# A change to a kernel

A Trainium2 kernel in raw Bass. Each change is traced through the code before it is run; then its result is given, and at the end why.

## The inputs

From the reference program:

~~~python
D_MODEL = 1024
BATCH = 1
SEQ = 512
DEPTH = 1
CHUNK = 64
N_LEFT_CHUNKS = 8
BAND = (N_LEFT_CHUNKS + 1) * CHUNK
A_HEADS = 8
A_HEAD_DIM = 64
A_WIDTH = A_HEADS * A_HEAD_DIM
REL_CLIP = 256
B_HEADS = 8
B_HEAD_DIM = 64
B_WIDTH = B_HEADS * B_HEAD_DIM
IDX_HEADS = 8
IDX_DIM = 32
TOPK_MAX = 256
Q_BLOCK = 128
ROPE_THETA = 500000.0
ROT_DIM_B = B_HEAD_DIM // 4
ROT_DIM_IDX = IDX_DIM // 4
EPS = 1e-6
NEG = -1e30
SPLIT_SIZES = (
    A_WIDTH, A_WIDTH, A_WIDTH, A_WIDTH,
    B_WIDTH, B_HEAD_DIM, B_HEAD_DIM, B_WIDTH,
    IDX_HEADS * IDX_DIM, IDX_DIM, IDX_HEADS,
    D_MODEL, D_MODEL,
)
IN_WIDTH = sum(SPLIT_SIZES)
DEPTH_2 = 2
N_MIXERS = 2
N_A_LAYERS = (DEPTH_2 + 1) // 2
N_B_LAYERS = DEPTH_2 // 2
HG_HEADS = 6
HG_KDIM = 128
HG_VDIM = 128
HG_CHUNK = 64
HG_F = HG_HEADS * HG_KDIM
HG_V = HG_HEADS * HG_VDIM
MLA_HEADS = 6
MLA_Q_LORA = 384
MLA_KV_LORA = 256
MLA_NOPE = 128
MLA_ROPE = 64
MLA_QK = MLA_NOPE + MLA_ROPE
MLA_VDIM = 128
ROPE_THETA_2 = 10000.0
MIX_W = 768
def setup_inputs(seed=0):
    out = dict(first_inputs(seed))
    for name, value in second_inputs(seed + 1).items():
        if name != "x":
            out[name + "_2"] = value
    return out
def setup_inputs(seed=0):
    import zlib
    import numpy as np
    out = dict(_drawn_inputs(seed))
    spreads = {}
    factors = {'norm_gain': 3.452,
     'b_merge': 8.0,
     'rel_bias': 5.569,
     'mix_norm_g_2': 3.402,
     'ffn_norm_g_2': 2.84,
     'mem_norm_g_2': 8.0,
     'mem_q_norm_g_2': 8.0,
     'mem_k_norm_g_2': 8.0,
     'conv_b_2': 2.913,
     'hg_lb_logits_2': 2.902,
     'hg_out_norm_g_2': 4.622,
     'mla_qa_norm_g_2': 8.0,
     'mla_kva_norm_g_2': 8.0,
     'mla_q_norm_g_2': 8.0,
     'mla_k_norm_g_2': 8.0}
    for name, (base, spread) in spreads.items():
        noise = np.random.default_rng([zlib.crc32(name.encode()), seed]).standard_normal(out[name].shape)
        drawn = base * np.exp(spread * noise) if base else spread * noise
        out[name] = __import__('jax').numpy.asarray(drawn.astype(out[name].dtype))
    for name, factor in factors.items():
        out[name] = (out[name] * factor).astype(out[name].dtype)
    return out
~~~

## The kernel

This version passes the check below. Parts that the changes do not touch are left out, as marked.

~~~python
import itertools
from contextlib import ExitStack
import numpy as np
import concourse.bass as bass
from concourse import mybir
F32 = mybir.dt.float32
F32R = mybir.dt.float32r
I32 = mybir.dt.int32
I8 = mybir.dt.int8
ALU = mybir.AluOpType
ACT = mybir.ActivationFunctionType
P = 128
TOK = 512
# ... lines 14 to 22 left out
DH = 64
# ... lines 24 to 31 left out
RING = 4
SPLIT = 2
SLAB = 1024
# ... lines 35 to 46 left out
        self.slabs, self.banks, self.kts, self.empties = slabs, banks, kts, empties
        self.done = slabs[-1] + 1
    def bank(self, t=0):
        return PLACE[self.banks[t]]
def plan_stream():
    jobs, emptied, place, before, n, u, at_ = {}, [], [], [], 0, 0, 0
    count = {"act": 0, "dve": 0}
    latest = {}
    def add(name, nslab, nbank, kts, who, among=(0, 1, 2, 3)):
# ... lines 56 to 58 left out
        for _ in range(nbank):
# ... lines 60 to 62 left out
            at_ = at_ % len(among) + 1
# ... lines 64 to 77 left out
    at_ = 0
    for k in range(KD):
        add(f"za{k}", 1, 1, KD, "act", (2, 4))
    at_ = 0
# ... lines 82 to 99 left out
    at_ = 0
# ... lines 101 to 104 left out
    at_ = 0
# ... lines 106 to 114 left out
    assert at_ % 4 == 0
# ... lines 116 to 124 left out
    add("uqr0", 1, 2, 3, "act")
    add("uqr1", 1, 1, 3, "act")
    for k in range(3):
        add(f"uqn{k}", 1, 2, 3, "act")
    at_ = 0
    add("uv0", 1, NT, 2, "act", (3, 2, 0, 1))
    at_ = 0
    add("uv1", 1, NT, 2, "act", (0, 1, 4, 3))
    at_ = 0
    ffn(1)
    return jobs, emptied, place, before, n
JOBS, EMPTIED, PLACE, BEFORE, NSLAB = plan_stream()
NSLAB += SPLIT
HALVED = [1] + list(range(JOBS["mk01"].slabs[0], JOBS["qm00"].slabs[0] + 1)) + [JOBS["wo02"].slabs[0]]
# ... lines 139 to 157 left out
HEADS, GROUPS = plan_heads()
def spread_of(name):
    return HEADS[name][0] - 2 * (name[:2] in ("ho", "kn"))
# ... lines 161 to 166 stand in the diff
KEY_ORDER = [0, 2, 1, 3]
YLSLOT = [0, 6, 2, 3, 4, 5]
LATENT_OUT = [11, 12, 14, 15, 16, 17, 13, 18]
# ... lines 170 to 176 left out
def build(nc, stream, xt_in, memt_in, pars, convp, consts, rope_tabs, toep, masks8, resets, cz_in, pos_in, out):
    with ExitStack() as ctx:
        BASE = 16512
        KB = 1024
        def at(name, shape, kb, dt=F32):
            return nc.alloc_sbuf_tensor_at(name, shape, dt, offset=BASE + int(kb * KB))
        def bank(name):
            return ctx.enter_context(nc.psum_tensor(name, [P, TOK], F32))
        def sem(name):
            return ctx.enter_context(nc.semaphore(name))
# ... lines 187 to 189 left out
        RAW = at("RAW", [P, RING, SLAB], 48)
        WH = at("WH", [P, SPLIT, SLAB], 64, F32R)
        WL = at("WL", [P, SPLIT, SLAB], 72, F32R)
        CONST = at("CONST", [P, 7, P], 80)
        IDENT, ONES, BONES, ROTB, ROTI, ROTM, CHB = (CONST[:, i, :] for i in range(7))
# ... lines 195 to 203 left out
        TMP = at("TMP", [P, 2, TOK], 110)
# ... lines 205 to 209 left out
        A0 = 115
# ... lines 211 to 250 left out
        YH = at("YH", [P, KD, TOK], A0 + 0, F32R)
        YL = at("YL", [P, KD, TOK], A0 + 16, F32R)
        HB = at("HB", [P, HG, TOK], A0 + 0)
# ... lines 254 to 271 left out
        QR = at("QR", [P, 3, TOK], A0 + 32)
# ... lines 273 to 280 left out
            (0, 4), (4, 8), (8, 16), (16, 24), (24, 28), (28, 32), (32, 36), (36, 40)))
        CKH = at("CKH", [P, 2, TOK], A0 + 72, F32R)
        CKL = at("CKL", [P, 2, TOK], A0 + 76, F32R)
        COSM = at("COSM", [P, TOK], A0 + 80)
# ... lines 285 to 290 stand in the diff
        KRH = at("KRH", [P, MLH, TOK], 16, F32R)
        KRL = at("KRL", [P, MLH, TOK], 32, F32R)
        QMS1 = [at(f"QMS1{p}", [P, 2, TOK], kb, F32R) for p, kb in enumerate((28, 44))]
        MKH1 = at("MKH1", [P, 4, MEM], A0 + 62, F32R)
# ... lines 295 to 300 left out
        def keys_and_queries(h, m):
            return bass.AP(tensor=HKQ[:, h, :].tensor, offset=TOK * h,
                           ap=[[2 * HG * TOK, P], [2 * m, TOK // (2 * m)], [HG * TOK + m, 2], [1, m]])
        DBS = ctx.enter_context(nc.psum_tensor("DB", [P, 4, TOK], F32))
        SC = [bank(f"SC{i}") for i in range(2)]
        TB = bank("TB")
        OB = bank("OB")
        DB = [DBS[:, i, :] for i in range(4)] + [TB[:, :]]
        RB = [TB, OB]
        RH = [RS, SB[:, 1, :]]
        LOGIT = (SC[0], SC[1], TB, OB)
        RELU = (SB[:, 0, :], SB[:, 1, :], PB[:, 0, :], PB[:, 1, :])
        SUMS_AT = {"mk": (SC[0], 0), "qm0": (SC[0], 16), "hoa": (TB, 16), "hob": (TB, 32), "hoc": (TB, 40),
# ... lines 314 to 333 left out
        raw_in = [sem(f"raw_in{i}") for i in range(RING)]
        hi_done = sem("hi_done")
        lo_done = sem("lo_done")
# ... lines 337 to 339 left out
        act_emptied = sem("act_emptied")
# ... lines 341 to 367 left out
        lat_ss = sem("lat_ss")
# ... lines 369 to 393 left out
        x_back = sem("x_back")
        squared = sem("squared")
        scaled = sem("scaled")
# ... lines 397 to 402 stand in the diff
        iacc_done = sem("iacc_done")
        qk_done = sem("qk_done")
        bm_done = sem("bm_done")
# ... lines 406 to 430 left out
        hs_sq = sem("hs_sq")
# ... lines 432 to 452 left out
        dve_chain = sem("dve_chain")
        act_chain = sem("act_chain")
        arena_free = sem("arena_free")
        gain_done = sem("gain_done")
# ... lines 457 to 502 left out
        def steps_m(l):
            for p in range(2):
                for i in range(NT):
                    for e in range(2):
# ... lines 507 to 511 left out
                        yield dict(rq=RQM[:, c:c + 1], both=RQM[:, c - e:c - e + 2], qk=qk, w=MEM,
                                   bias=CZ[:, 0:MEM],
                                   v=[MVT[l][:, s, DH * h:DH * h + DH] for s in range(2)],
                                   bank=MOUT[l][p], o=MOUT[l][p][r, P * i:P * i + P], first=(i == 0 and e == 0), last=(i == NT - 1 and e == 1),
                                   kind=f"m{l}", grp=p)
        def steps_l():
            for j in range(0, MLH, 2):
                for i in range(NT):
                    for e in range(2):
# ... lines 521 to 523 left out
                        yield dict(rq=HR[:, GROUPS["qn"][0] % 2, c, :],
# ... lines 525 to 529 left out
                                   bank=OUT2[e], o=OUT2[e][:, P * i:P * i + P], first=(i == 0), last=(i == NT - 1),
# ... lines 531 to 540 left out
        for name, it in (("ab", list(steps_a()) + list(steps_b())), ("m0", list(steps_m(0))),
                         ("lm", list(steps_lm()))):
# ... lines 543 to 560 left out
        def _(sp):
            sp.dma_start(RAW[:, 0, :], stream[0]).then_inc(raw_in[0], 16)
            for k in range(0, KD, 2):
                sp.dma_start(X[:, k, :], xt_in[k]).then_inc(x_in[k], 16)
                if k == 4:
                    sp.dma_start(RAW[:, 1, :], stream[1]).then_inc(raw_in[1], 16)
            sp.dma_start(CONST[:, :, :], consts).then_inc(consts_in, 16)
            for j in range(2, RING):
                sp.dma_start(RAW[:, j, :], stream[j]).then_inc(raw_in[j], 16)
            for i, t in enumerate((COSI, SINI, COSB, SINB)):
# ... lines 571 to 584 stand in the diff
            sp.wait_ge(out_done, 16 * KD)
        @block.gpsimd
        def _(pool):
            def low(j, n):
                s = j % SPLIT
                pool.wait_ge(hi_done, n + 1)
                nc.gpsimd.tensor_tensor(WL[:, s, :], RAW[:, j, :], WH[:, s, :].bitcast(F32),
                                        ALU.subtract).then_inc(lo_done, 1)
            def lows(first, end):
                a, b = -(-first // RING), end // RING
                if b <= a:
                    for n in range(first, end):
                        low(n % RING, n)
                    return
                for n in range(first, a * RING):
                    low(n % RING, n)
                with pool.Fori(a, b) as it:
                    for j in range(RING):
                        low(j, it * RING + j)
                for n in range(b * RING, end):
                    low(n % RING, n)
            def low_in_halves(n):
                a, b = slice(0, SLAB // 2), slice(SLAB // 2, SLAB)
                pool.wait_ge(hi_half, HALVED.index(n) + 1)
                nc.gpsimd.tensor_tensor(WL[:, n % SPLIT, a], RAW[:, n % RING, a], WH[:, n % SPLIT, a].bitcast(F32),
                                        ALU.subtract).then_inc(lo_half, 1)
                pool.wait_ge(hi_done, n + 1)
                nc.gpsimd.tensor_tensor(WL[:, n % SPLIT, b], RAW[:, n % RING, b], WH[:, n % SPLIT, b].bitcast(F32),
                                        ALU.subtract).then_inc(lo_done, 1)
            s0 = JOBS["hg0"].slabs[0]
# ... lines 615 to 624 left out
            n = JOBS["va"].slabs[0] + 1
            lows(2, n)
            for p in range(4):
                query_rest(p)
                if p % 2:
                    low(n % RING, n)
                    n += 1
            pool.wait_ge(vb_turned, 1)
            pool.wait_ge(roped, 4)
            nc.gpsimd.memset(QBT[:, :, :], 0.0).then_inc(turn_clear, 1)
            m = JOBS["qb2"].slabs[0] + 1
# ... lines 636 to 638 left out
            low(m % RING, m)
# ... lines 640 to 642 left out
            lows(m, JOBS["za7"].done + SPLIT)
# ... lines 644 to 689 left out
        def _(pe):
            mm = nc.tensor.matmul
            def wait_empty(u):
                if BEFORE[u] is not None:
                    who, c = EMPTIED[BEFORE[u]]
                    pe.wait_ge(act_emptied if who == "act" else dve_emptied, c)
# ... lines 696 to 698 left out
            def feature_tiles(name, hi, lo, n=TOK, xready=None, inputs=None):
# ... lines 700 to 703 left out
                for k in range(job.kts):
# ... lines 705 to 708 left out
                    elif k % 8 == 0 or sl in HALVED and k % 8 == 4:
                        pe.wait_ge(lo_done, sl + 1)
# ... lines 711 to 723 left out
            def packed_tiles(name, operands, part=None):
# ... lines 725 to 727 left out
                pe.wait_ge(lo_done, sl + 1)
                for a, (hi, lo) in enumerate(operands):
                    wait_empty(job.banks[a])
# ... lines 731 to 745 left out
            def token_tiles(name, hi, lo, n, tiles=NT, xready=None, part=None):
                job = JOBS[name]
                per = job.kts // len(job.slabs)
                for j, sl in enumerate(job.slabs):
                    s = sl % SPLIT
                    for kk in range(per):
# ... lines 752 to 754 left out
                        elif kk == (per // 2 if sl in HALVED else 0):
                            pe.wait_ge(lo_done, sl + 1)
                        if xready is not None:
                            pe.wait_ge(xl_done, xready + k + 1)
                        for t in range(tiles):
                            if k == 0:
                                wait_empty(job.banks[t])
# ... lines 762 to 798 left out
            def attention(seg, banks_read, beside=None, pieces=lambda k: 2 * (k >= 2), third=(), turned=()):
                n, twos, late = len(seg), seg[0][0]["kind"] == "a", seg[0][0]["kind"] == "m1"
                def values_of(pair):
                    pe.wait_ge(pt_done, pair[0]["g"] // 2 + 1)
                    if pair[0]["first"] and pair[1]["left"]:
# ... lines 804 to 806 left out
                    for t in range(nv):
                        for e, s in enumerate(pair):
                            last = mm(s["o"], s["v"][t], pt[:, e, P * t:P * t + P], start=(t == 0), stop=(t == nv - 1))
# ... lines 810 to 812 left out
                for k in range(n + 3 + late):
                    if k < n:
# ... lines 815 to 824 left out
                        if pair[0]["kind"] == "b" and pair[0]["first"]:
# ... lines 826 to 830 left out
                        if pair[0]["kind"] == "l" and pair[0]["first"]:
# ... lines 832 to 834 left out
                        for a, s in ([(a, s) for s in pair for a in parts] if pair[0]["kind"] == "m1" else itertools.product(parts, pair)):
                            last = mm(s["score"][:, 0:s["w"]], *s["qk"][a], start=(a == 0), stop=(a == len(s["qk"]) - 1))
                            if a == len(s["qk"]) - 1:
                                last.then_inc(qk_done, 1)
                    for _ in range(pieces(k) if beside is not None else 0):
                        next(beside, None)
# ... lines 841 to 854 left out
                            pe.wait_ge(nrm_done, s["g"] + 1)
                            for t in range(s["w"] // P):
                                last = nc.tensor.transpose(tb[:, e, P * t:P * t + P], PROB[s["g"] % 4][:, P * t:P * t + P], IDENT)
                        last.then_inc(tr_done, 1)
# ... lines 859 to 866 stand in the diff
                q0, names, m, nt = GROUPS[group]
                bank_, c0 = SUMS_AT[group]
                idxs = HEADS[names[a]][1]
                c = c0 + m * nt * a
                o, idx = bank_[:, c:c + m * nt], idxs[part]
                mat = BONES[:, 0:P:DH] if m == 2 else ONES[:, 0:1]
                sq = (TMP[:, int(names[a][2]) % 2, :] if group[:2] == "ho" else square_at(idx))[:, 0:P * nt]
                pe.wait_ge(hs_sq, idx + 1)
                if group == "qn":
                    o = bank_[:, c0 + 8 * (a // 2) + (a % 2) * (part == 0):c0 + 8 * (a // 2) + 8]
                    mat = BONES[:, 0:P:DH] if part else mat
                    sum_cols(o, sq, mat, part == 1 and a == 0, part == 0 and a == MLH - 1, 2).then_inc(hs_ss, 1)
                else:
                    sum_cols(o, sq, mat, part == 0, part == len(idxs) - 1).then_inc(hs_ss, 1)
            def head_spread(name, bank_=None):
                q = spread_of(name)
                pe.wait_ge(hs_bc, q + 1)
                if name[:2] == "kn":
                    pe.wait_ge(*((gain_done, 1) if name in ("kn0", "kn1") else (hs_done, HEADS[name][0] - 1)))
                group = name[:2] if name[:2] in GROUPS else name[:3] if name[:3] in GROUPS else name
                n = TOK if group[:2] == "ho" else P * GROUPS[group][3]
                src = HB[:, int(name[2]), :] if group[:2] == "ho" else RH[q % 2]
                if group == "mk":
                    c = slice(MEM * (q % 2), MEM * (q % 2) + MEM)
                    bank_, src = (SC[1], OB)[q // 2][:, c], RH[q // 2][:, c]
                spread(bank_ if bank_ is not None else (SC[1], OB)[q % 2], src[:, 0:n]).then_inc(hs_rb, 1)
            pe.wait_ge(zeros_set, 1)
            for _ in range(5):
                mm(OB[:, :], PT[:, 0, 0:P], PT[:, 0, :], start=True, stop=True)
# ... lines 896 to 898 left out
            for k, _ in enumerate(feature_tiles("iq1", xh, xl)):
                if k == 6:
                    norm_sum(0)
                    pe.wait_ge(*emptied("vbiw"))
                    for t in range(NT):
                        last = nc.tensor.transpose(TB[:, 128 * t:128 * t + 72], SQ[0:72, 1, P * t:P * t + P],
# ... lines 905 to 909 left out
            rotate(0, ROTI, IQ[:, 0, :], emptied("iq0"))
            rotate(1, ROTI, IQ[:, 1, :], emptied("iq1"))
            feature_job("qa0", xh, xl)
            rotate(2, ROTI, IK[:, :], emptied("ikb"))
            rotate(3, ROTB, KBT[:, :], emptied("ikb"))
# ... lines 915 to 917 left out
            pe.wait_ge(roped, 4)
            for i in range(1, NT):
                for four in range(IDXH // 4):
                    if n:
                        pe.wait_ge(irelu_done, n)
                    for h in range(4):
                        r = slice(IDXD * h, IDXD * h + IDXD)
                        mm(LOGIT[h][:, 0:P * (i + 1)], IQ[r, four, P * i:P * i + P], IK[r, 0:P * (i + 1)],
# ... lines 926 to 933 left out
            pe.wait_ge(*emptied("ka3", dve_emptied))
            pe.wait_ge(*emptied("va"))
# ... lines 936 to 1025 left out
            def other_tiles(h, first, end):
                pe.wait_ge(lv_cp, 10 * h + (9 if end == 4 else 10))
# ... lines 1028 to 1033 left out
            first, second = (feature_tiles(f"wo0{k}", lambda j: YH[:, WO0[j], :],
                                           lambda j: YL[:, YLSLOT[WO0[j]], :] if WO0[j] < HG else YLM[:, WO0[j] - HG, :],
                                           inputs=output_ready) for k in range(2))
            def output_spread(a):
                pe.wait_ge(*((ho_out, 4), (ho_out, 5), emptied("hg4", dve_emptied), (lv_cp, 59), (lv_cp, 60), (ho_out, 6))[a])
# ... lines 1039 to 1044 left out
            for h in range(HG):
                tiles = GATE_AT.get(h, [1, 2, 3, 4, 5, 7, 7, 8])
                for l in range(10):
                    if l:
                        level(h, l)
                    if h and l == 6:
                        if h == 1:
                            pe.wait_ge(*emptied("hg0", dve_emptied))
# ... lines 1053 to 1086 left out
            def tail(l, hi, lo, ni, inputs, jobs=range(KD)):
                for k in jobs:
                    feature_job(f"wo{l}{k}", hi, lo, inputs=inputs if k == 0 else None)
                feature_job(f"ua{l}_0", xh, xl, inputs=lambda j: emptied(f"wo{l}{j}", dve_emptied))
# ... lines 1091 to 1097 left out
                s0, u0 = ja.slabs[0], ja.banks[0]
                d0 = EMPTIED[u0 - 4][1]
                with pe.Fori(1, FF // 2) as it:
                    for j in range(4):
                        pe.wait_ge(dve_emptied, it * 4 + (d0 + j))
                        pe.wait_ge(lo_done, it * 4 + (s0 + j + 1))
                        s = (s0 + j) % SPLIT
                        for k in range(KD):
                            c = slice(P * k, P * k + P)
                            o = DB[j][:, :]
                            mm(o, WH[:, s, c], xh(k), start=(k == 0), stop=False)
                            mm(o, WH[:, s, c], xl(k), start=False, stop=False)
                            last = mm(o, WL[:, s, c], xh(k), start=False, stop=(k == KD - 1))
                        last.then_inc(slab_used, 1)
                jd = JOBS[f"dn{l}0"]
                s0, u0 = jd.slabs[0], jd.banks[0]
                d0 = EMPTIED[BEFORE[u0]][1]
                with pe.Fori(0, KD // 4) as it:
                    for j in range(4):
                        pe.wait_ge(dve_emptied, it * 4 + (d0 + j))
                        o = DB[j][:, :]
                        for k in range(FF):
                            sl = s0 + 3 * j + k // 8
                            s, c = sl % SPLIT, slice(P * (k % 8), P * (k % 8) + P)
                            if k % 8 == 0:
                                pe.wait_ge(lo_done, it * 12 + (sl + 1))
                            if j == 0:
                                pe.wait_ge(g_done, FF * l + k + 1)
                            mm(o, WH[:, s, c], GH[:, k, :], start=(k == 0), stop=False)
                            mm(o, WH[:, s, c], GL[:, k, :], start=False, stop=False)
                            last = mm(o, WL[:, s, c], GH[:, k, :], start=False, stop=(k == FF - 1))
# ... lines 1129 to 1133 left out
            feature_job("ckv0", xh, xl, inputs=lambda j: emptied(f"dn0{j}", dve_emptied))
# ... lines 1135 to 1140 left out
            pe.wait_ge(kpe_sq, 1)
            sum_cols(SC[0][:, 76:80], PB[:, 2, :], BONES[:, 0:1]).then_inc(kpe_ss, 1)
            for k in range(1, 3):
# ... lines 1144 to 1151 stand in the diff
            cq, ckv = (lambda j: CQH[:, j, :], lambda j: CQL[:, j, :]), (lambda j: CKH[:, j, :], lambda j: CKL[:, j, :])
            pe.wait_ge(*emptied("ckv1", dve_emptied))
            packed_job("ukn0", [ckv] * 4, ukn_part)
            pe.wait_ge(lat_acc, 2)
            sum_cols(OB[:, 8:12], PB[:, 0, :], ONES[:, 0:1]).then_inc(lat_ss, 1)
            packed_job("ukn1", [ckv] * 2)
            for k, _ in enumerate(feature_tiles("qm10", xh, xl)):
# ... lines 1159 to 1165 stand in the diff
            key_sums(3)
            pe.wait_ge(*emptied("cq2", dve_emptied))
# ... lines 1168 to 1190 stand in the diff
                head_sum("qn", k)
            pe.drain().then_inc(arena_free, 1)
            head_sum("qn", 2)
# ... lines 1194 to 1199 left out
            pe.wait_ge(roped, 12)
# ... lines 1201 to 1207 left out
            attention(segments["lm"], [emptied("uv0", t=1)], itertools.chain(values, output),
                      lambda k: {0: 1, 1: 1, n + 1: 2, n + 2: 2, n + 3: 1}.get(k, 0), [(qn_sum, 1), (hs_done, HEADS["kn5"][0] + 1)],
                      [emptied("uv1", t=1)])
# ... lines 1211 to 1214 left out
        def _(act):
            A = nc.scalar.activation
            split_next = [0]
            def high(n, turn=0, turns=0):
                if n >= SPLIT:
                    act.wait_ge(slab_used, turn * turns + (n - SPLIT + 1))
                act.wait_ge(raw_in[n % RING], turn * (16 * turns // RING) + 16 * (n // RING + 1))
                if n in HALVED:
                    A(WH[:, n % SPLIT, 0:SLAB // 2], RAW[:, n % RING, 0:SLAB // 2], ACT.Copy).then_inc(hi_half, 1)
                    A(WH[:, n % SPLIT, SLAB // 2:], RAW[:, n % RING, SLAB // 2:], ACT.Copy).then_inc(hi_done, 1)
                else:
                    A(WH[:, n % SPLIT, :], RAW[:, n % RING, :], ACT.Copy).then_inc(hi_done, 1)
            def split_past(name):
                while split_next[0] < JOBS[name].done + SPLIT:
                    high(split_next[0])
                    split_next[0] += 1
            def split_to(name):
                while split_next[0] <= JOBS[name].slabs[-1]:
                    high(split_next[0])
                    split_next[0] += 1
            def job_ready(name):
                split_past(name)
                act.wait_ge(slab_used, JOBS[name].done)
            def evac(name, dst, func=ACT.Copy, t=0, width=TOK, **kw):
                job_ready(name)
                A(dst, DB[JOBS[name].bank(t)][:, 0:width], func, **kw).then_inc(act_emptied, 1)
            def norm_squares(ni, src, ready, n=TOK, tiles=range(KD)):
                for k in tiles:
# ... lines 1243 to 1245 left out
                    A(SQ[:, k % 2, 0:n] if k else PB[:, 0, 0:n], src(k), ACT.Square).then_inc(sq_done, 1)
# ... lines 1247 to 1264 left out
            def head_square(idx, src, n=TOK):
# ... lines 1266 to 1271 left out
                A(square_at(idx)[:, 0:n], src, ACT.Square).then_inc(hs_sq, 1)
# ... lines 1273 to 1333 left out
            A(SQ[0:72, 1, :], DB[JOBS["vbiw"].bank()][0:72, :], ACT.Copy).then_inc(act_emptied, 1)
# ... lines 1335 to 1352 left out
            last.then_inc(act_emptied, 1)
# ... lines 1354 to 1368 left out
            act.wait_ge(roped, 4)
# ... lines 1370 to 1372 left out
            def first_query_high(p):
                act.wait_ge(dve_emptied, EMPTIED[JOBS[f"qa{p}"].banks[0]][1])
                A(QS[:, 2 * p, :], QA[:, p, :], ACT.Copy).then_inc(qa_high, 1)
            def first_key_high(p):
                act.wait_ge(dve_emptied, EMPTIED[JOBS[f"ka{p}"].banks[0]][1])
                A(key_high(p, 0), KA[:, p, :], ACT.Copy).then_inc(ka_high, 1)
            def rows_to(out, src, done):
                act.dma_start(out.bitcast(F32), src.bitcast(F32)).then_inc(done, 16)
# ... lines 1381 to 1394 left out
            for t in range(NT):
# ... lines 1396 to 1399 left out
                A(VA[:, t, :], DB[JOBS["va"].bank(t)][:, :], ACT.Identity, scale=NR[:, t, :]).then_inc(act_emptied, 1)
# ... lines 1401 to 1416 left out
            act.wait_ge(act_emptied, EMPTIED[JOBS["qb3"].banks[0]][1])
            for h in range(P // DH):
                for to, at_ in ((DH * h, DH * h + 8), (DH * h + 8, DH * h)):
                    act.dma_start(QBT[to:to + 8, :, :], QB[at_:at_ + 8, :, :]).then_inc(qb_turned, 16)
# ... lines 1421 to 1424 left out
            def query_high(p):
                act.wait_ge(roped, 5 + p)
# ... lines 1427 to 1436 left out
            def next_bias(s):
                done, at_ = divmod(s["g"] // 2 - 5, 4)
# ... lines 1439 to 1446 left out
            act.wait_ge(act_emptied, EMPTIED[JOBS["za7"].banks[0]][1])
# ... lines 1448 to 1475 left out
            def memory_values(l):
                job_ready(f"mv{l}")
                for t in range(2):
                    A(MVT[l][:, t, :], DB[JOBS[f"mv{l}"].bank(t)][:, 0:MEM], ACT.Identity, scale=ST[:, 28 + t:29 + t]
                      ).then_inc(act_emptied, 1)
            def memory_squares(l):
                for k in range(2):
                    act.wait_ge(dve_emptied, EMPTIED[JOBS[f"mk{l}{k}"].banks[0]][1])
# ... lines 1484 to 1498 left out
            act.wait_ge(act_emptied, EMPTIED[JOBS["qm01"].banks[0]][1])
            for k in range(2):
                head_square(HEADS[f"qm0{k}"][1][0], QM[:, k, :])
            for k in range(HG):
# ... lines 1503 to 1509 left out
                A(HK[:, k, :], b[:, :], ACT.Sigmoid, scale=-1.0).then_inc(act_emptied, 1)
# ... lines 1511 to 1516 left out
            for k in range(HG):
                if k == 4:
                    split_past("hq0")
                act.wait_ge(act_emptied, EMPTIED[JOBS[f"hf{k}"].banks[0]][1])
                A(HB[:, k, :], HB[:, k, :], ACT.Ln, scale=LBC[:, 30 + k:31 + k], bias=LBC[:, 24 + k:25 + k]).then_inc(hf_ln, 1)
            for k in range(HG):
                split_past(f"hq{k}")
                act.wait_ge(rscaled, HG + k + 1)
                A(HQ[:, k, :], DB[JOBS[f"hq{k}"].bank()], ACT.Silu).then_inc(act_emptied, 1)
            def values(k, tiles=range(NT)):
                for t in tiles:
                    A(HV[:, t, 384 * k:384 * k + 384], DB[JOBS[f"hv{k}"].bank(t)][:, 0:384], ACT.Identity,
                      scale=ST[:, 24 + t:25 + t]).then_inc(act_emptied, 1)
            def next_slab(s):
# ... lines 1531 to 1535 left out
                if s["g"] % 2 and k == 3:
                    act.wait_ge(slab_used, JOBS["hv0"].done)
# ... lines 1538 to 1546 left out
            act.wait_ge(slab_used, JOBS["hv1"].done)
            values(1, (0, 1))
            act.wait_ge(act_emptied, EMPTIED[JOBS["hv1"].banks[1]][1])
# ... lines 1550 to 1558 left out
            def square(use, src):
                if use >= 2:
                    act.wait_ge(hs_ss, HEADS[f"ho{use - 2}"][1][0] + 1)
                A(TMP[:, use % 2, :], src, ACT.Square).then_inc(hs_sq, 1)
# ... lines 1563 to 1603 left out
            def tail(l, ni):
# ... lines 1605 to 1610 left out
                with act.Fori(0, FF // 2) as it:
                    for jj in range(2):
# ... lines 1613 to 1621 left out
                        act.wait_ge(dve_emptied, it * 4 + (EMPTIED[u0 + 2 * jj][1]))
# ... lines 1623 to 1638 left out
            def evacuated(name, t=0):
                act.wait_ge(act_emptied, EMPTIED[JOBS[name].banks[t]][1])
# ... lines 1641 to 1656 left out
            for h in range(3):
                act.wait_ge(ukn_part, h + 1)
                A(KN[:, h, :], DB[JOBS["ukn0"].bank(h)], ACT.Copy).then_inc(act_emptied, 1)
# ... lines 1660 to 1685 left out
            for k in range(3):
# ... lines 1687 to 1689 left out
                A(QR[:, k, :], b[:, :], ACT.Identity, scale=col("qn", 1)).then_inc(act_emptied, 1)
            def rope_high(k):
                act.wait_ge(roped, 10 + k)
                for e, r in enumerate(HALF):
                    A(QRS[2 * k + e][r, :], QR[r, k, :], ACT.Copy).then_inc(qr_high, 1)
# ... lines 1695 to 1715 left out
            def head_values(k):
                act.wait_ge(slab_used, JOBS[f"uv{k}"].done)
                for t in range(NT):
                    A(MV[:, t, 384 * k:384 * k + 384], DB[JOBS[f"uv{k}"].bank(t)][:, 0:384], ACT.Identity,
                      scale=VSCALE[:, t:t + 1]).then_inc(act_emptied, 1)
# ... lines 1721 to 1734 left out
        def _(dve):
# ... lines 1736 to 1753 left out
            def first_scaled(name):
                dve.wait_ge(slab_used, JOBS[name].done)
                b = DB[JOBS[name].bank()]
                V.tensor_tensor(b, b, ROOT0[:, :], ALU.mult).then_inc(xscaled, 1)
            def first_out(name, dst, scale=1.0):
                dve.wait_ge(slab_used, JOBS[name].done)
# ... lines 1760 to 1767 left out
            def rope(r, x, cos, sin, turned, ready):
                dve.wait_ge(*ready)
                if r:
                    dve.wait_ge(roped, r)
                link(V.tensor_tensor(TMP[:, 0, :], turned, sin, ALU.mult))
                link(V.tensor_tensor(x, x, cos, ALU.mult))
                V.tensor_tensor(x, x, TMP[:, 0, :], ALU.add).then_inc(roped, 1)
# ... lines 1775 to 1800 left out
            def group_out(s):
                dve.wait_ge(pv_done, s["g"] // 2 + 1)
                p, src = s["grp"], s["bank"][:, :]
                if s["kind"] in "ab":
# ... lines 1805 to 1807 left out
                    src = TMP[:, 0, :]
# ... lines 1809 to 1811 left out
                else:
                    t = p + 6 * (s["kind"] == "m1")
                    dve.wait_ge(o_high, LATENT_OUT[t] - 10)
                    V.tensor_tensor(YL1[:, t, :], src, YH1[:, t, :].bitcast(F32), ALU.subtract).then_inc(o_out, 1)
# ... lines 1816 to 1819 left out
                V.tensor_tensor(low, src, hi[:, t, :].bitcast(F32), ALU.subtract).then_inc(o_out, 1)
# ... lines 1821 to 1854 left out
                            V.scalar_tensor_tensor(least, least, -1.0, s["both"], ALU.mult, ALU.mult).then_inc(bm_done, 2)
# ... lines 1856 to 1970 left out
            for k in range(KD):
                first_scaled(f"zb{k}")
                j = JOBS[f"pab{k}"]
                dve.wait_ge(slab_used, j.done)
                dve.wait_ge(za_gate, k + 1)
                V.tensor_tensor(TMP[:, 0, :], DB[j.bank()][:, :], ZA[:, k, :], ALU.mult).then_inc(dve_emptied, 1)
                dve.wait_ge(act_emptied, EMPTIED[JOBS[f"zb{k}"].banks[0]][1])
                V.tensor_tensor(TMP[:, 1, :], DB[j.bank(1)][:, :], SQ[:, k % 2, :], ALU.mult).then_inc(dve_emptied, 1)
                dve.wait_ge(dve_emptied, EMPTIED[j.banks[1]][1])
# ... lines 1980 to 1987 left out
            for k in range(KD):
                j = JOBS[f"o1_{k}"]
                dve.wait_ge(slab_used, j.done)
# ... lines 1991 to 2008 left out
            V.tensor_copy(PB[:, 2, :], TB[:, :]).then_inc(acc_done, 1)
            V.tensor_copy(TMP[:, 1, :], OB[:, :]).then_inc(acc_done, 1)
            def memory_keys(l):
                for k in range(2):
                    j = JOBS[f"mk{l}{k}"]
                    dve.wait_ge(slab_used, j.done)
# ... lines 2015 to 2024 left out
            for src, dst in ((24, RS), (20, TMP[:, 0, :])):
                V.tensor_copy(dst[:, 0:TOK].rearrange("p (t n) -> p t n", n=P),
                              ST[:, src:src + 4].rearrange("p (t o) -> p t o", o=1).broadcast_to([P, NT, P])).then_inc(rs_ready, 1)
# ... lines 2028 to 2037 left out
            def root_scaled(name):
                dve.wait_ge(slab_used, JOBS[name].done)
# ... lines 2040 to 2096 left out
            def output_made(h, bank_):
                dve.wait_ge(hs_rb, spread_of(f"ho{h}") + 1)
                link(V.scalar_tensor_tensor(bank_, HQ[:, h, :], LBC[:, 0:1], bank_, ALU.mult, ALU.mult))
                dve.wait_ge(dve_emptied, EMPTIED[JOBS[f"hg{h}"].banks[0]][1])
                V.tensor_tensor(bank_, bank_, HGT[:, h, :], ALU.mult).then_inc(out_made, 1)
            def output_gated(h):
                dve.wait_ge(hs_sq, HEADS[f"ho{h}"][1][0] + 1)
                dve.wait_ge(dve_emptied, EMPTIED[JOBS[f"hg{h}"].banks[0]][1])
# ... lines 2105 to 2208 left out
            def tail(l, ni, gain):
                link(V.memset(SC[1][:, :], 0.0))
                for k in range(KD):
                    j = JOBS[f"wo{l}{k}"]
                    dve.wait_ge(slab_used, j.done)
# ... lines 2214 to 2253 left out
                with dve.Fori(0, KD // 4) as it:
                    for j in range(4):
                        dve.wait_ge(slab_used, it * 12 + (s0 + 3 * j + 3))
                        x = flat(X[:, bass.ds(it * 4 + j, 1), :])
                        if l == 0:
                            V.tensor_tensor(DB[j], DB[j], x, ALU.add).then_inc(sum_made, 1)
                            late_low(it * 4 + (LATE[5] + j), bass.ds(it * 4 + j, 1), j, PAR[:, bass.ds(it * 4 + (COLS["mix1"][0] + j), 1)])
# ... lines 2261 to 2287 left out
            link(V.tensor_scalar(ang, PT[:, 0, :], col("inv"), None, ALU.mult))
# ... lines 2289 to 2293 left out
            V.tensor_scalar(KPR[:, :], DB[JOBS["kpe"].bank()], col("kn", 1), None, ALU.mult).then_inc(dve_emptied, 1)
# ... lines 2295 to 2311 left out
            link(V.scalar_tensor_tensor(EPSQ, OB[:, 8:12], 1.0 / 384, EPSV, ALU.mult, ALU.add))
            link(V.tensor_scalar(EPSQ, EPSQ, 192 * EPS, None, ALU.mult))
            dve.wait_ge(kv_spread, 1)
            dve.wait_ge(dve_emptied, EMPTIED[JOBS["kpe"].banks[0]][1])
# ... lines 2316 to 2322 stand in the diff
                for half in HALF:
                    V.tensor_tensor(MKL1[half, e:4:2, :], MKT[1][r, :, :], MKH1[r, e:4:2, :].bitcast(F32),
                                    ALU.subtract).then_inc(mk_low, 1)
            for p in range(2):
# ... lines 2327 to 2330 left out
            dve.wait_ge(hs_ss, HEADS["kn5"][1][0] + 1)
            kn, c = HR[:, GROUPS["kn"][0] % 2, 0:24, 0], SUMS_AT["kn"][1]
            V.tensor_tensor(kn.rearrange("p (h t) -> p h t", t=NT), SC[0][:, c:c + 24].rearrange("p (h t) -> p h t", t=NT),
                            KS[:, :, :].broadcast_to([P, MLH, NT]), ALU.add).then_inc(kn_sum, 1)
# ... lines 2335 to 2341 stand in the diff
                    link(V.scalar_tensor_tensor(KN[:, h, :], KN[:, h, :], GAINQK, r, ALU.mult, ALU.mult))
                    V.tensor_tensor(KRD[:, h, :], KPR[:, :], r, ALU.mult).then_inc(hs_done, 1)
            def rope_low(k):
                for e, r in enumerate(HALF):
# ... lines 2346 to 2355 stand in the diff
            rope_low(2)
            query_roots("qm1")
            dve.wait_ge(hs_ss, max(HEADS[f"qn{h}"][1][0] for h in range(MLH)) + 1)
            qn, c = HR[:, GROUPS["qn"][0] % 2, 0:24, 0], SUMS_AT["qn"][1]
# ... lines 2360 to 2368 left out
def host_layout(inputs):
# ... lines 2370 to 2372 left out
    o = np.concatenate([[0], np.cumsum(sizes)])
    qa, ka, va, ga, qb, kb, vb, gb, iq, ik, iw, za, zb = (w_in[:, o[i]:o[i + 1]] for i in range(13))
    stream = np.zeros((NSLAB, P, SLAB), np.float32)
    def tiles(w):
        return w.reshape(-1, P, w.shape[1]).transpose(1, 0, 2)
    def feature(name, w):
        t = tiles(w)
        for a, n in enumerate(JOBS[name].slabs):
            part = t[:, 8 * a:8 * a + 8, :]
            stream[n, :, :part.shape[1] * P] = part.reshape(P, -1)
    def packed(name, ws):
        stream[JOBS[name].slabs[0], :, :P * JOBS[name].kts * len(ws)] = np.concatenate(
            [tiles(w) for w in ws], 1).reshape(P, -1)
    def token(name, w):
        t, slabs = tiles(w), JOBS[name].slabs
        per = t.shape[1] // len(slabs)
        for a, n in enumerate(slabs):
            part = t[:, per * a:per * a + per, :]
            stream[n, :, :per * w.shape[1]] = part.reshape(P, -1)
    def c(w, k):
        return w[:, P * k:P * k + P]
    feature("vbiw", np.concatenate([vb, iw, np.zeros((D, P - DH - IDXH), np.float32)], 1))
    feature("iq0", c(iq, 0))
    feature("iq1", c(iq, 1))
    feature("ikb", np.concatenate([kb, ik, np.zeros((D, P - DH - IDXD), np.float32)], 1))
# ... lines 2398 to 2429 left out
    feature("kpe", np.concatenate([mlw[:, 640:704]] * 2, 1))
    uq = f["mla_w_uq_2"][0].reshape(384, MLH, 192)
    ukv = f["mla_w_ukv_2"][0].reshape(256, MLH, 256)
    uqr = [uq[:, 2 * k:2 * k + 2, P:].reshape(384, P) for k in range(3)]
    for k in range(3):
        packed(f"uqn{k}", [uq[:, h, :P] for h in (2 * k, 2 * k + 1)])
    packed("uqr0", uqr[:2])
    packed("uqr1", uqr[2:])
# ... lines 2438 to 2441 left out
    def cols(v):
        return v.reshape(-1, P).T
    inv_m = (np.float32(10000.0) ** (-np.arange(32, dtype=np.float32) / np.float32(32))).astype(np.float32)
    pars = np.zeros((P, NCOL), np.float32)
    qn, kn = f["mla_q_norm_g_2"][0], f["mla_k_norm_g_2"][0]
    for name, v in (("norm_gain", cols(f["norm_gain"][0])), ("final_gain", cols(f["final_norm_gain"])),
                    ("mix0", cols(f["mix_norm_g_2"][0])), ("mix1", cols(f["mix_norm_g_2"][1])),
                    ("ffn0", cols(f["ffn_norm_g_2"][0])), ("ffn1", cols(f["ffn_norm_g_2"][1])),
                    ("mem0", cols(f["mem_norm_g_2"][0])), ("mem1", cols(f["mem_norm_g_2"][1])),
                    ("bm0", cols(f["b_merge"][0, 0])), ("bm1", cols(f["b_merge"][0, 1])),
                    ("mq0", cols(np.tile(f["mem_q_norm_g_2"][0], 2))), ("mq1", cols(np.tile(f["mem_q_norm_g_2"][1], 2))),
                    ("mk0", cols(np.tile(f["mem_k_norm_g_2"][0], 2))), ("mk1", cols(np.tile(f["mem_k_norm_g_2"][1], 2))),
                    ("lb", cols(f["hg_lb_logits_2"])), ("onorm", cols(f["hg_out_norm_g_2"][0])),
# ... lines 2455 to 2461 stand in the diff
    for l in range(2):
        for half in range(2):
            for tap in range(3):
                convp[:, l, :, 4 * half + tap] = cols(f["conv_w_2"][l, tap, 2816 * half:2816 * half + 2816])
            convp[:, l, :, 4 * half + 3] = cols(f["conv_b_2"][l, 2816 * half:2816 * half + 2816])
# ... lines 2467 to 2478 left out
    def rope_table(head, rot):
        half = rot // 2
        inv = (np.float32(500000.0) ** (-np.arange(half, dtype=np.float32) / np.float32(half))).astype(np.float32)
        ang = (np.arange(TOK, dtype=np.float32)[None, :] * inv[:, None]).astype(np.float64)
# ... lines 2483 to 2490 left out
    at_ = 256 + np.minimum(part - c_ + TOK - P, 256)
    toep = f["rel_bias"][0][:, at_].reshape(4, 2, P, TOK).transpose(0, 2, 1, 3).copy()
# ... lines 2493 to 2495 left out
    masks8 = np.concatenate(levels + [s_ == t_], 1).astype(np.int32)
# ... lines 2497 to 2500 left out
    return dict(stream=stream, xt=xt, memt=memt, pars=pars, convp=convp, consts=consts, rope=rope_tabs,
# ... lines 2502 to 2516 left out
~~~

## The check

Each version is built for the chip and then run in the instruction-level simulator with its race detector on. The run must end, and the outputs must be finite and agree with the reference within bounds. A version can fail by a data race, a semaphore race, a deadlock, NaN or inf, wrong values, a read of memory that it has not written, or a refusal by the build. The simulator fills memory that was never written with NaN and refuses most reads of bytes that still belong to an earlier tile.

## Change 1, to the kernel above

~~~diff
--- before.py
+++ after.py
@@ -161,6 +161,7 @@
 def rooted(q):
     return q - (q > 5)
 SCALED = [f"{g}{k}" for g in ("ga", "gb", "za", "zb") for k in range(KD if g[0] == "z" else 4)]
+TURNED = [(0, 32), (32, 0), (64, 96), (96, 64)]
 SPREAD_AT = [(4, 4), (5, 4), (5, 6)]
 GATE_AT = {0: [1, 2, 4, 5, 7, 7], 5: [0, 1, 1, 2, 2, 3, 4, 5]}
 CROSSED = {(0, 1): 0, (1, 2): 1, (2, 3): 2, (0, 2): 3, (1, 3): 4, (0, 3): 5}
@@ -285,6 +286,9 @@
         SINM = at("SINM", [P, TOK], A0 + 82)
         POSI = at("POSI", [P, TOK], A0 + 84, I32)
         KPR = at("KPR", [P, TOK], A0 + 60)
+        KPT = at("KPT", [P, TOK], A0 + 28)
+        QRT = at("QRT", [P, 2, TOK], A0 + 28)
+        QRT2 = at("QRT2", [P, TOK], A0 + 86)
         PT3 = at("PT3", [P, 2, TOK], A0 + 80)
         QRS = [at(f"QRS{h}", [P, TOK], A0 + kb, F32R) for h, kb in enumerate((38, 40, 42, 84, 86, 70))]
         KRD = at("KRD", [P, MLH, TOK], 32)
@@ -397,6 +401,8 @@
         rot_done = sem("rot_done")
         turn_clear = sem("turn_clear")
         qb_turned = sem("qb_turned")
+        kp_turned = sem("kp_turned")
+        qr_turned = [sem(f"qr_turned{i}") for i in range(2)]
         roped = sem("roped")
         ilog_done = sem("ilog_done")
         irelu_done = sem("irelu_done")
@@ -571,14 +577,36 @@
                 sp.dma_start(t[:, :], rope_tabs[i]).then_inc(tabs_in, 16)
             sp.dma_start(CZ[:, :], cz_in).then_inc(tabs_in, 16)
             sp.dma_start(CW[:, :, :, :], convp).then_inc(tabs_in, 16)
-            with sp.Fori(1, NSLAB // RING) as it:
-                for j in range(RING):
-                    sp.wait_ge(lo_done, it * RING + (j - RING + 1))
-                    sp.dma_start(RAW[:, j, :], stream[bass.ds(it * RING + j, 1)].rearrange("o p n -> (o p) n")
-                                 ).then_inc(raw_in[j], 16)
-            for n in range(NSLAB // RING * RING, NSLAB):
+            def load(j, n):
                 sp.wait_ge(lo_done, n - RING + 1)
-                sp.dma_start(RAW[:, n % RING, :], stream[n]).then_inc(raw_in[n % RING], 16)
+                sp.dma_start(RAW[:, j, :], stream[n]).then_inc(raw_in[j], 16)
+            def loads(first, end):
+                a, b = -(-first // RING), end // RING
+                for n in range(first, a * RING):
+                    load(n % RING, n)
+                with sp.Fori(a, b) as it:
+                    for j in range(RING):
+                        sp.wait_ge(lo_done, it * RING + (j - RING + 1))
+                        sp.dma_start(RAW[:, j, :], stream[bass.ds(it * RING + j, 1)].rearrange("o p n -> (o p) n")
+                                     ).then_inc(raw_in[j], 16)
+                for n in range(b * RING, end):
+                    load(n % RING, n)
+            def swap(out, src, done):
+                for to, at_ in TURNED:
+                    sp.dma_start(out[to:to + 32], src[at_:at_ + 32]).then_inc(done, 16)
+            n = JOBS["uqn0"].slabs[0]
+            loads(RING, n)
+            sp.wait_ge(gain_done, 1)
+            swap(KPT, KPR, kp_turned)
+            for n in range(n, n + 4):
+                load(n % RING, n)
+            sp.wait_ge(roped, 9)
+            sp.wait_ge(act_emptied, EMPTIED[JOBS["uqr0"].banks[1]][1])
+            swap(QRT, QR[:, 0:2, :], qr_turned[0])
+            load((n + 1) % RING, n + 1)
+            sp.wait_ge(act_emptied, EMPTIED[JOBS["uqr1"].banks[0]][1])
+            swap(QRT2, QR[:, 2, :], qr_turned[1])
+            loads(n + 2, NSLAB)
             for m in range(KD):
                 sp.wait_ge(dve_emptied, EMPTIED[JOBS[f"dn1{m}"].banks[0]][1])
                 sp.dma_start(out[m], X[:, m, :]).then_inc(out_done, 16)
@@ -859,8 +887,8 @@
             def rotate(r, mat, src, ready):
                 pe.wait_ge(*ready)
                 if r >= 2:
-                    pe.wait_ge(roped, r - 1 if r < 8 else r)
-                mm(RB[r % 2 if r < 8 else 0][:, :], mat, src, start=True, stop=True).then_inc(rot_done, 1)
+                    pe.wait_ge(roped, r - 1)
+                mm(RB[r % 2][:, :], mat, src, start=True, stop=True).then_inc(rot_done, 1)
             def emptied(name, by=act_emptied, t=-1):
                 return by, EMPTIED[JOBS[name].banks[t]][1]
             def head_sum(group, a, part=0):
@@ -1144,8 +1172,6 @@
                 feature_job(f"cq{k}", xh, xl)
             pe.wait_ge(kv_bc, 1)
             spread(SC[1], RS[:, :]).then_inc(kv_spread, 1)
-            def turn(k):
-                rotate(9 + k, ROTM, QR[:, k, :], emptied(f"uqr{k // 2}"))
             def key_sums(*heads):
                 for h in heads:
                     head_sum("kn", h)
@@ -1159,7 +1185,6 @@
                 if k == 3:
                     key_sums(0)
             key_sums(1)
-            rotate(8, ROTM, KPR[:, :], (gain_done, 1))
             for k, _ in enumerate(feature_tiles("qm11", xh, xl)):
                 if k == 3:
                     key_sums(2)
@@ -1168,23 +1193,21 @@
             for h, _ in zip((4, 5), packed_tiles("uqr0", [cq] * 2)):
                 key_sums(h)
             packed_job("uqr1", [cq])
+            pe.wait_ge(gain_done, 1)
             head_sum("qm1", 0)
-            turn(0)
             first, second = packed_tiles("uqn0", [cq] * 2), packed_tiles("uqn1", [cq] * 2)
             next(first)
             head_sum("qm1", 1)
             next(first)
             pe.wait_ge(kn_sum, 1)
             head_sum("qn", 0, 1)
-            turn(1)
+            next(second)
             pe.wait_ge(qm_sum, 2)
             for k in range(2):
                 head_spread(f"kn{k}")
-            next(second)
             head_sum("qn", 2, 1)
             next(second)
             head_sum("qn", 4, 1)
-            turn(2)
             for k in range(2, 4):
                 head_spread(f"kn{k}")
             for k, _ in enumerate(packed_tiles("uqn2", [cq] * 2)):
@@ -2316,7 +2339,7 @@
             V.tensor_tensor(KPR[:, :], KPR[:, :], SC[1][:, :], ALU.mult).then_inc(gain_done, 1)
             dve.wait_ge(sin_done, 2)
             dve.wait_ge(gain_done, 1)
-            rope(8, KPR[:, :], COSM[:, :], SINM[:, :], TB[:, :], (rot_done, 5))
+            rope(8, KPR[:, :], COSM[:, :], SINM[:, :], KPT[:, :], (kp_turned, 64))
             dve.wait_ge(roped, 9)
             for e, r in enumerate(HALF):
                 dve.wait_ge(mk_high, 2 * e + 2)
@@ -2335,7 +2358,7 @@
             query_sums("qm1")
             dve.wait_ge(kn_std, 1)
             V.reciprocal(kn, kn).then_inc(kn_root, 1)
-            rope(9, QR[:, 0, :], COSM[:, :], SINM[:, :], TB[:, :], (rot_done, 6))
+            rope(9, QR[:, 0, :], COSM[:, :], SINM[:, :], QRT[:, 0, :], (qr_turned[0], 64))
             def keys(*heads):
                 for h in heads:
                     r = head_root(f"kn{h}")
@@ -2346,10 +2369,10 @@
                     dve.wait_ge(qr_high, 2 * k + e + 1)
                     V.tensor_tensor(QRS[2 * k + e][HALF[1 - e], :], QR[r, k, :], QRS[2 * k + e][r, :].bitcast(F32),
                                     ALU.subtract).then_inc(qr_low, 1)
-            rope(10, QR[:, 1, :], COSM[:, :], SINM[:, :], TB[:, :], (rot_done, 7))
+            rope(10, QR[:, 1, :], COSM[:, :], SINM[:, :], QRT[:, 1, :], (qr_turned[0], 64))
             keys(0, 1)
             rope_low(0)
-            rope(11, QR[:, 2, :], COSM[:, :], SINM[:, :], TB[:, :], (rot_done, 8))
+            rope(11, QR[:, 2, :], COSM[:, :], SINM[:, :], QRT2[:, :], (qr_turned[1], 64))
             keys(2, 3)
             rope_low(1)
             keys(4, 5)
@@ -2455,7 +2478,7 @@
                     ("qa", cols(f["mla_qa_norm_g_2"][0])), ("kva", cols(f["mla_kva_norm_g_2"][0])),
                     ("qn", cols(np.concatenate([qn[:P], qn[P:], qn[P:]]))),
                     ("kn", cols(np.concatenate([kn[:P], kn[P:], kn[P:]]))),
-                    ("inv", cols(np.tile(inv_m, 4))),
+                    ("inv", cols(np.concatenate([-inv_m, inv_m, -inv_m, inv_m]))),
                     ("eps", np.tile(np.array([EPS, DH * EPS, 192 * EPS], np.float32), (P, 1)))):
         pars[:, COLS[name][0]:COLS[name][0] + COLS[name][1]] = v
     convp = np.zeros((P, 2, FF, 8), np.float32)
~~~

### Trace

**1. The hunks, in order.**
- `TURNED` is added: four (to, from) pairs of 32 partitions.
- New SBUF names: `KPT` at A0+28 (2 KiB), `QRT` at A0+28 (4 KiB), `QRT2` at A0+86 (2 KiB).
- New semaphores: `kp_turned` and `qr_turned[0..1]`.
- The SP load loop is split into `load`/`loads`, and three `swap` groups are put between loads.
- `rotate` loses its r ≥ 8 arms.
- `turn` and `rotate(8, …)` go from PE. A `gain_done` wait is added before `head_sum("qm1", 0)`, and the first `next(second)` moves up.
- `rope(8..11)` read SBUF instead of `TB` and wait on DMA semaphores.
- `inv` becomes [-inv, inv, -inv, inv].

**2. Arithmetic of the swap.** `out[to:to+32] = src[at_:at_+32]` gives rows 0–31 from 32–63, 32–63 from 0–31, 64–95 from 96–127, and 96–127 from 64–95. The matrix route would put -x2 in the first half and x1 in the second, if `ROTM` is an ordinary half rotation (its construction is left out). Here the sign moves into the sine: `ang` is `PT` times `col("inv")`, so rows 0–31 get -a. Then x·cos(-a) + x2·sin(-a) = x1·cos a - x2·sin a, and the second half gives x2·cos a + x1·sin a. Both 64-row heads repeat the pattern. Is the range reduction odd-safe for negative angles? Its lines are left out, so this stays a risk for F.

**3. Slab order on SP.** Let n0 be the slab of `uqn0`. The printed `add` calls give uqr0 = n0-2, uqr1 = n0-1, uqn0..2 = n0..n0+2, uv0 = n0+3, uv1 = n0+4. `loads(RING, n)` has a = 1 and an empty prelude; the loop covers whole rings and reaches n0-1. The `for` then loads n0..n0+3 and leaves n = n0+3. `load((n + 1) % RING, n + 1)` is n0+4, and `loads(n + 2, NSLAB)` starts at n0+5. No slab is skipped or doubled; the slot is always index mod 4, and each load waits `lo_done` ≥ n-3, which is slab n-4 finished by Pool, as in the old code.

**4. Does SP block a slab that its own wait needs?**
- First wait: `gain_done` ≥ 1, with slabs up to n0-1 issued. The DVE line that sets it follows `kv_spread` and the `kpe` emptying. PE issues `kv_spread` before `ckv1` and its followers. The `OB[:, 8:12]` sum (`lat_ss`) is issued after `ukn0`. All these slabs are below n0. ACT first meets slab n0 through `job_ready("uqr0")`, which splits while index < n0-1+2, so index n0. ACT can stall there without holding a printed producer of `gain_done`. ACT lines 1660–1685 are left out.
- Loads n0..n0+3: the last needs `lo_done` ≥ n0, slab uqr1. Its `high` needs `slab_used` ≥ n0-2, met before uqr0 is used. Met.
- Second wait: `roped` ≥ 9 needs `kp_turned`, already issued, and `sin_done`. Then comes `act_emptied` for uqr0's second bank, needing PE's uqr0 and slab n0 loaded. Met.
- Load n0+4 needs `lo_done` ≥ n0+1. `high(n0)` needs `slab_used` ≥ n0-1, which is uqr0 consumed. Met.
- Third wait: uqr1's evacuation. `job_ready("uqr1")` splits n0+1, loaded already, and needs `slab_used` ≥ n0, which uqr1 itself gives. Met.
- n0+5 is first wanted by `split_past("uv0")`, later. No cycle closes.

**5. Does the moved `next(second)` create a PE cycle?** Five consecutive banks in rotation of four: uqr0 b, b+1; uqr1 b+2; uqn0 b+3, b; uqn1 b+1. So uqn1's first `wait_empty` needs uqr0's second bank emptied. The removed `turn(1)` waited on exactly `emptied("uqr0")` at the same place. It also needs `lo_done` ≥ n0+2, hence ACT at `job_ready("uqr1")`, after two QR evacuations. The sums ahead of it (`qm1` 0, 1 and `qn` 0) are the same as before. What it newly precedes is the `qm_sum` wait and `head_spread("kn0"/"kn1")`, which no printed ACT line needs before uqr1. The square-slot waits of `head_square` are left out.

**6. Key swap data order.** `KPR` is multiplied by `SC[1]` in the DVE product that increments `gain_done`; SP waits for it and then reads. `rope(8)` begins with `dve.wait_ge(kp_turned, 64)`, so its in-place `x` multiply follows all four reads. Four DMAs of 16 make 64, and only the full total is used. The Trainium skill's DMA page warns that partial counts of DMAs sharing a semaphore prove nothing; the full sum is not partial.

**7. Query swaps.** `QR` slots 0 and 1 are written by ACT copies that increment `act_emptied`; the wait is at `banks[1]` of uqr0, the later of the two. Could a later ACT square still read `QR` while `rope(9)` overwrites it? Lines 1687–1689 are left out; the old `rope(9)` was ordered behind `emptied("uqr0")` too, so no edge specific to it went away. Rope 9 and rope 10 both wait `qr_turned[0]` ≥ 64, so neither changes its source while it is being read. Rope 11 waits `qr_turned[1]` ≥ 64.

**8. Shared bytes.** `KPT` and `QRT` share A0+28. The QRT DMAs wait `roped` ≥ 9, and rope 8 increments only in its third instruction, after the linked read of `KPT`. `QRT2` covers A0+86..88, exactly `QRS[4]`. That is written by `rope_high(2)` after `roped` ≥ 12, whose increment follows rope 11's read of `QRT2`. `QR` begins at A0+32, where `QRT` ends; `SINM` and `POSI` end at 84 and 86. Older tenants of A0+28..32 (such as `YL`, 16..32) and of A0+86 belong to an earlier layer as far as printed; allocations in 211–281 are partly left out.

**9. PE waits lost.** `rotate(8)` held `key_sums(2..5)` behind `gain_done`. These write `SC[0]`, as `key_sums(0)` and `(1)` do before any `gain_done` wait. The gain product reads `SC[1]`, which is not written by key sums; `head_spread("kn0")` to `SC[1]`/`OB` still waits `gain_done`. The sums of `qm1` get their own `gain_done` wait. `TB` loses four writes and four reads together, and the attention phase still waits `roped` ≥ 12. No printed wait now asks `rot_done` above 4.

**10. Legality.** DVE now takes two SBUF inputs, `KPT`/`QRT`/`QRT2` and `SINM`, all starting at partition 0. The Vector engine page's hang concerns inputs in different quadrants, so it does not apply. The DMAs keep partitions in dim 0, 32 rows with a contiguous tail, SBUF to SBUF; they cross no dtype.

**11. Weighing.** No printed line gives a fault. The riskiest new access is the `QRT2` write over `QRS[4]`'s bytes, closed by `roped` ≥ 12 before `rope_high(2)`. What remains is unseen: older users of A0+28..32 and A0+86, and the reduction of negative angles. The forecast is a pass, with a race on the reused bytes or wrong values as the likeliest alternatives.

Verdict before the run: it passes the check (chance of passing: 73 in 100).

### Result

The version passed the check. It also gave the right result on a Trainium2 chip.

## Why change 1 passed

A near version failed with a data race:

~~~text
PsumBankConflict: PSUM bank conflict (core 0): PE WRITE(OB) and the earlier DVE READ(OB) both use PSUM bank 7, partitions 0-31, and nothing orders them: the earlier instruction is DVE instruction #1227 and engine PE is only synchronized with DVE instructions through #1226.
[cut]
~~~

From that version to this one:

~~~diff
--- before.py
+++ after.py
@@ -1194,4 +1194,5 @@
                 key_sums(h)
             packed_job("uqr1", [cq])
+            pe.wait_ge(gain_done, 1)
             head_sum("qm1", 0)
             first, second = packed_tiles("uqn0", [cq] * 2), packed_tiles("uqn1", [cq] * 2)
~~~

The place most easily broken is PSUM bank `OB`. DVE reads it in `scalar_tensor_tensor(EPSQ, OB[:, 8:12], …)`, and that read precedes the product that increments `gain_done`. In the parent kernel PE waited for `gain_done` inside `rotate(8, ROTM, KPR[:, :], (gain_done, 1))`, ahead of `head_sum("qm1", 0)`. The change deletes that rotation and with it the wait. The added `pe.wait_ge(gain_done, 1)` before `head_sum("qm1", 0)` puts it back.

The near version differs only by lacking this line. It fails with a PE write of `OB` against DVE read #1227, while PE is synchronized with DVE only through #1226. The read is likely the `EPSQ` one and the write likely the `qm1` sum, whose place in `SUMS_AT` is left out. `head_spread("kn1")` waits `gain_done` by itself.

The deciding rule is in the message and in the Trainium skill's PSUM page: two engines on one bank and quadrant need an order, whatever the columns. The swaps hold as well: `rope(8…11)` wait for full counts of 64, and `QRT2` is read before `roped` reaches 12, after which `rope_high(2)` writes those bytes.

The trace in hindsight. Step 9 came nearest: it notes that `rotate(8)` carried a `gain_done` wait and that "The sums of `qm1` get their own `gain_done` wait". It argued from `SC[0]` and `SC[1]`, though, named `OB` only for `head_spread`, and never set the DVE read of `OB[:, 8:12]` against the next PE write of `OB`. Step 11 therefore named `QRT2` as the riskiest access instead.

Step 5 is false in "Five consecutive banks": uqr0, uqr1, uqn0 and uqn1 take 2 + 1 + 2 + 2 = 7 uses, six of them listed. Its conclusion about `emptied("uqr0")` stands.

Step 4 is false in "PE issues `kv_spread` before `ckv1`": after `kv_spread` PE only waits for `emptied("ckv1", dve_emptied)`, so the matmuls of `ckv1` come earlier. Its conclusion that these slabs lie below n0 does not depend on that order.

Steps 2, 4, 5, 7 and 8 leaned on left-out lines. The pass settles for the check the doubts about negative angles and about earlier tenants of A0+28 and A0+86; the right result on the chip agrees.

To carry over. When a removed PE instruction carried a semaphore wait, list every later PE write to a PSUM bank that the wait also kept behind another engine's read, and check that a remaining or added wait still orders each one.
